# A change to a kernel

A Trainium2 kernel in Tile. Each change is traced through the code before it is run; then its result is given, and at the end why.

## The inputs

From the reference program:

~~~python
D_MODEL = 1024
BATCH = 1
SEQ = 256
DEPTH = 2
D_FF = 2816
A_CHUNK = 128
A_GROUPS = 4
A_GROUP_DIM = 128
A_WIDTH = A_GROUPS * A_GROUP_DIM
B_WINDOW = 128
B_Q_HEADS = 8
B_KV_HEADS = 2
B_HEAD_DIM = 64
B_Q_PER_KV = B_Q_HEADS // B_KV_HEADS
B_WIDTH = B_Q_HEADS * B_HEAD_DIM
B_KV_WIDTH = B_KV_HEADS * B_HEAD_DIM
C_CHUNK = 128
C_HEADS = 4
C_QK_DIM = 128
C_V_DIM = 256
C_QK_WIDTH = C_HEADS * C_QK_DIM
C_V_WIDTH = C_HEADS * C_V_DIM
SPLIT_SIZES = (A_WIDTH, A_WIDTH,
               B_WIDTH, B_KV_WIDTH, B_KV_WIDTH,
               C_QK_WIDTH, C_QK_WIDTH, C_V_WIDTH, C_V_WIDTH,
               3 * D_MODEL)
IN_WIDTH = sum(SPLIT_SIZES)
NORM_EPS = 1e-6
GN_EPS = 1e-5
kernel_name = "hybrid_gmlp_swa_retention_macaron"
_first_inputs = setup_inputs
_narrow_inputs = setup_inputs
~~~

The reference program's inputs, by name, type and shape:

~~~text
x: float32 [1, 256, 1024]
ffn1_norm: float32 [2, 1024]
ffn1_w_in: float32 [2, 1024, 5632]
ffn1_w_out: float32 [2, 2816, 1024]
mix_norm: float32 [2, 1024]
w_in: float32 [2, 1024, 7936]
b_gate: float32 [2, 3072]
gmlp_v_norm: float32 [2, 512]
gmlp_w_s: float32 [2, 4, 128, 128]
gmlp_b_s: float32 [2, 4, 128]
attn_sinks: float32 [2, 8]
ret_gn: float32 [2, 1024]
w_branch_a: float32 [2, 512, 1024]
w_branch_b: float32 [2, 512, 1024]
w_branch_c: float32 [2, 1024, 1024]
w_out: float32 [2, 1024, 1024]
ffn2_norm: float32 [2, 1024]
ffn2_w_in: float32 [2, 1024, 5632]
ffn2_w_out: float32 [2, 2816, 1024]
final_norm: float32 [1024]
~~~

## The kernel

This version passes the check below.

~~~python
from contextlib import ExitStack
import numpy as np
import concourse.bass as bass
import concourse.tile as tile
from concourse import mybir
from concourse._compat import with_exitstack
F32 = mybir.dt.float32
F32R = mybir.dt.float32r
AF = mybir.ActivationFunctionType
ALU = mybir.AluOpType
AX = mybir.AxisListType
P = 128
D = 1024
T = 256
L = 2
DFF = 2816
KD = D // P
KF = DFF // P
NORM_EPS = 1e-6
GN_EPS = 1e-5
A_U, A_V, B_Q, B_K, B_V = 0, 512, 1024, 1536, 1664
C_Q, C_K, C_V, C_G, GATE = 1792, 2304, 2816, 3840, 4864
UNIT = 1024
CHUNK = 2
WAIT = 1
STEPS = 1
NEG = -1.0e30
V_N1, V_NM, V_N2, V_BG, V_GN, V_LEN = 0, 8, 16, 24, 48, 56
K_DIST, K_DEC, K_QW, K_KW, K_LEN = 0, 256, 768, 1280, 1284
LAST = [(0, 512), (512, 256), (768, 256)]
@with_exitstack
def trunk(ctx: ExitStack, tc: tile.TileContext, xt, wst, vecs, rows, fin, wsp, consts, out):
    nc = tc.nc
    n_units = wst.shape[0] * CHUNK
    cp = ctx.enter_context(tc.tile_pool(name="cp", bufs=1))
    xp = ctx.enter_context(tc.tile_pool(name="xp", bufs=1))
    rawp = ctx.enter_context(tc.tile_pool(name="rawp", bufs=3))
    wp = ctx.enter_context(tc.tile_pool(name="wp", bufs=4))
    big = ctx.enter_context(tc.tile_pool(name="big", bufs=9))
    low = ctx.enter_context(tc.tile_pool(name="low", bufs=5))
    tmp = ctx.enter_context(tc.tile_pool(name="tmp", bufs=2))
    sml = ctx.enter_context(tc.tile_pool(name="sml", bufs=4))
    psa = ctx.enter_context(tc.tile_pool(name="psa", bufs=3, space=bass.MemoryType.PSUM))
    psb = ctx.enter_context(tc.tile_pool(name="psb", bufs=2, space=bass.MemoryType.PSUM))
    def t8(name, shape=(P, 8, T), dt=F32):
        return big.tile(list(shape), dt, tag="t8", name=name)
    def t4(name, shape, dt=F32):
        return low.tile(list(shape), dt, tag="t4", name=name)
    def halves(name, src):
        t = t4(name, (P, 2, 512), F32R)
        nc.scalar.copy(t[:, 0], src)
        nc.vector.tensor_tensor(t[:, 1], src, t[:, 0].bitcast(F32), ALU.subtract)
        return t
    def mm3(o, a, b, start, stop):
        mm(o, a[0], b[0], start, False)
        mm(o, a[0], b[1], False, False)
        mm(o, a[1], b[0], False, stop)
    def tm(name, shape=(P, 2, T), dt=F32):
        return tmp.tile(list(shape), dt, tag="tm", name=name)
    def ps(name, shape=(P, 512)):
        return psb.tile(list(shape), F32, tag="ps", name=name)
    class Split:
        def __init__(self, name, n, pool=None):
            if pool is None:
                self.tiles = [t8(f"{name}{i}", (P, 4, 2, T), F32R) for i in range((n + 3) // 4)]
                self.per = 4
            else:
                self.tiles = [pool.tile([P, n, 2, T], F32R, tag="xs", name=name)]
                self.per = n
        def both(self, k):
            return self.tiles[k // self.per][:, k % self.per]
        def part(self, k, i, n=1):
            k0 = k % self.per
            t = self.tiles[k // self.per]
            return t[:, k0, i, :] if n == 1 else t[:, k0 : k0 + n, i, :]
        def put(self, k, n, src):
            hi = self.part(k, 0, n)
            nc.scalar.copy(hi, src)
            nc.vector.tensor_tensor(self.part(k, 1, n), src, hi.bitcast(F32), ALU.subtract)
    side = []
    def start(gen):
        side.append(gen)
    def tick():
        left = STEPS
        for g in list(side):
            try:
                if next(g) is not WAIT:
                    left -= 1
                    if left == 0:
                        return
            except StopIteration:
                side.remove(g)
    def finish(gen):
        if gen in side:
            side.remove(gen)
            for _ in gen:
                pass
    state = {"unit": 0, "raw": None, "at": UNIT, "hi": None, "lo": None}
    def unit():
        u = state["unit"]
        if u:
            tick()
        state["unit"] += 1
        pieces = 2 if u == 0 else 1
        if u % CHUNK == 0 and u:
            raw = rawp.tile([P, CHUNK, UNIT], F32, tag="raw", name=f"raw{u}")
            nc.sync.dma_start(raw, wst[u // CHUNK].rearrange("p (a b) -> p a b", a=CHUNK))
            state["raw"] = raw
        src = state["raw"][:, u % CHUNK, :]
        hi = wp.tile([P, UNIT], F32R, tag="hi", name=f"whi{u}")
        lo = wp.tile([P, UNIT], F32R, tag="lo", name=f"wlo{u}")
        w = UNIT // pieces
        for i in range(pieces):
            sl = slice(i * w, (i + 1) * w)
            nc.scalar.copy(hi[:, sl], src[:, sl])
            nc.vector.tensor_tensor(lo[:, sl], src[:, sl], hi[:, sl].bitcast(F32), ALU.subtract)
            if u == 0:
                take_first(i)
        state.update(hi=hi, lo=lo, at=0)
    def weights(width):
        if state["at"] == UNIT:
            unit()
        a = state["at"]
        state["at"] = a + width
        return state["hi"][:, a : a + width], state["lo"][:, a : a + width]
    def mm(o, a, b, start, stop):
        nc.tensor.matmul(o, a, b, start=start, stop=stop, skip_group_check=True)
    def feat(name, nk, xs, paired=True):
        ac = psa.tile([P, 2, 2, T], F32, tag="acc", name=name)
        for k in range(nk):
            hi, lo = weights(2 * P)
            for c in range(2):
                if paired:
                    mm(ac[:, c], hi[:, c * P : (c + 1) * P], xs.both(k), k == 0, False)
                else:
                    for i in range(2):
                        mm(ac[:, c, 0, :], hi[:, c * P : (c + 1) * P], xs.part(k, i), k == 0 and i == 0, False)
                mm(ac[:, c, 0, :], lo[:, c * P : (c + 1) * P], xs.part(k, 0), False, k == nk - 1)
        return ac
    def join(out_ap, ac):
        nc.scalar.copy(out_ap, ac[:, :, 1, :])
        nc.vector.tensor_tensor(out_ap, ac[:, :, 0, :], out_ap, ALU.add)
    def toks(name, nk, xs, width, apart=0):
        if apart:
            ac = [ps(f"{name}{s}") for s in range(2)]
        else:
            t = psa.tile([P, 2, 512], F32, tag="acc", name=name)
            ac = [t[:, s] for s in range(2)]
        def add(k, s, hi, lo):
            a, b = [xs.part(k, i)[:, s * P : (s + 1) * P] for i in range(2)]
            o = ac[s][:, 0:width]
            mm(o, a, hi, k == 0, False)
            mm(o, b, hi, False, False)
            mm(o, a, lo, False, k == nk - 1)
        for k in range(nk - apart):
            w = weights(width)
            for s in range(2):
                add(k, s, *w)
        ends = [(k, weights(width)) for k in range(nk - apart, nk)]
        for s in range(2):
            for k, w in ends:
                add(k, s, *w)
        return ac
    vec = cp.tile([P, L * V_LEN], F32, name="vec")
    nc.scalar.dma_start(vec, vecs)
    xT = xp.tile([P, KD, T], F32, name="xT")
    raw = rawp.tile([P, CHUNK, UNIT], F32, tag="raw", name="raw0")
    state["raw"] = raw
    for x0, x1, w0, w1 in ((0, 2, 0, 512), (2, 4, 512, 1024), (4, 8, 1024, 2048)):
        nc.sync.dma_start(xT[:, x0:x1, :], xt[:, x0:x1, :])
        nc.sync.dma_start(raw.rearrange("p a b -> p (a b)")[:, w0:w1], wst[0][:, w0:w1])
    con = cp.tile([P, K_LEN], F32, name="con")
    ones = cp.tile([P, 1], F32, name="ones")
    nc.vector.memset(ones, 1.0)
    nhalf = cp.tile([P, 2], F32, name="nhalf")
    nc.vector.memset(nhalf, -0.5)
    ident = cp.tile([P, P], F32, name="ident")
    nc.gpsimd.memset(ident, 1.0)
    nc.gpsimd.affine_select(
        ident, ident, pattern=[[-1, P]], compare_op=ALU.is_equal, fill=0.0, base=0, channel_multiplier=1
    )
    keys = cp.tile([P, 2, 2, T], F32R, name="keys")
    vals = cp.tile([P, 2, 2, 2, P], F32R, name="vals")
    zero = tm("zero", (P, 512))
    nc.gpsimd.memset(zero, 0.0)
    for i in range(2):
        nc.vector.tensor_copy(keys[:, i].rearrange("p a b -> p (a b)"), zero)
        nc.vector.tensor_copy(vals[:, i].rearrange("p a b c -> p (a b c)"), zero)
    def vcol(l, at, c):
        i = l * V_LEN + at + c
        return vec[:, i : i + 1]
    class Norm:
        def __init__(self, l, at, name):
            self.l, self.at, self.name = l, at, name
            self.xs = Split(f"xs{name}", KD, xp)
            self.sq = sml.tile([P, 2, T], F32, tag="sq", bufs=1, name=f"sq{name}")
            self.rb = self.rt = None
        def take(self, c):
            g = vcol(self.l, self.at, c)
            hi = self.xs.part(c, 0)
            nc.scalar.activation(hi, xT[:, c, :], AF.Copy, scale=g)
            nc.vector.scalar_tensor_tensor(
                self.xs.part(c, 1), xT[:, c, :], g, hi.bitcast(F32), ALU.mult, ALU.subtract
            )
        def square(self, c):
            xv = xT[:, c : c + 2, :]
            if c == 0:
                nc.scalar.activation(self.sq, xv, AF.Square)
            else:
                s = tm(f"s{self.name}_{c}")
                nc.scalar.activation(s, xv, AF.Square)
                nc.vector.tensor_tensor(self.sq, self.sq, s, ALU.add)
        def steps(self, wait=1):
            for _ in range(wait):
                yield WAIT
            n = self.name
            p1 = ps(f"ms{n}")
            for s in range(2):
                for j in range(2):
                    mm(p1[:, s : s + 1], self.sq[:, j, s * P : (s + 1) * P], ones, j == 0, j == 1)
            ms = sml.tile([P, 2], F32, tag="ms", name=f"msb{n}")
            nc.vector.tensor_scalar(ms, p1[:, 0:2], 1.0 / D, NORM_EPS, ALU.mult, ALU.add)
            rt = sml.tile([P, 2], F32, tag="rt", name=f"rt{n}")
            nc.gpsimd.tensor_tensor(rt, ms, nhalf, ALU.pow)
            yield
            p2 = ps(f"rb{n}")
            for s in range(2):
                mm(p2[:, s * P : (s + 1) * P], rt[:, s : s + 1].to_broadcast([P, P]), ident, True, True)
            rb = sml.tile([P, T], F32, tag="rb", bufs=2, name=f"rbs{n}")
            nc.vector.tensor_copy(rb, p2[:, 0:T])
            self.rb, self.rt = rb, rt
    def wide(rb):
        return rb[:, None, :].to_broadcast([P, 2, T])
    def ffn_in(st):
        n = st.name
        norm = st.steps()
        start(norm)
        h = Split(f"h{n}", KF)
        s2 = None
        for f in range(KF):
            if f % 2 == 0:
                s2 = tmp.tile([P, 2, 2, T], F32, tag="s2", name=f"s2{n}{f}")
            ac = feat(f"f{n}{f}", KD, st.xs)
            join(s2[:, f % 2], ac)
            if f % 2 == 0:
                continue
            finish(norm)
            a, b = s2[:, :, 0, :], s2[:, :, 1, :]
            nc.vector.tensor_tensor(a, a, wide(st.rb), ALU.mult)
            nc.scalar.activation(a, a, AF.Silu)
            nc.vector.tensor_tensor(a, a, b, ALU.mult)
            h.put(f - 1, 2, a)
        return h
    def ffn(st, nxt):
        n = st.name
        h = ffn_in(st)
        rh = sml.tile([P, T], F32, tag="rh", name=f"rh{n}", bufs=1)
        nc.vector.tensor_scalar(rh, st.rb, 0.5, None, ALU.mult)
        for c in range(0, KD, 2):
            ac = feat(f"o{n}{c}", KF, h)
            t = tm(f"ot{n}{c}")
            join(t, ac)
            nc.vector.tensor_tensor(t, t, wide(rh), ALU.mult)
            nc.vector.tensor_tensor(xT[:, c : c + 2, :], xT[:, c : c + 2, :], t, ALU.add)
            nxt.take(c)
            nxt.take(c + 1)
            nxt.square(c)
    def ffn_last(st):
        gain = t8("gain", (P, D))
        nc.sync.dma_start(gain, fin)
        y = t8("y", (P, 2, D))
        def turn():
            yield
            for s in range(2):
                for q in range(2):
                    yield
                    p = ps(f"xt{s}{q}")
                    for j in range(4):
                        nc.tensor.transpose(
                            p[:, j * P : (j + 1) * P], xT[:, 4 * q + j, s * P : (s + 1) * P], ident
                        )
                    nc.scalar.copy(y[:, s, q * 512 : (q + 1) * 512], p)
        turning = turn()
        start(turning)
        h = ffn_in(st)
        finish(turning)
        rh = sml.tile([P, 2], F32, tag="rs", name="rhl")
        nc.vector.tensor_scalar(rh, st.rt, 0.5, None, ALU.mult)
        cuts = LAST
        ss = sml.tile([P, 2, 4], F32, tag="ss", name="ssl")
        for i, (c0, w) in enumerate(cuts):
            ac = toks(f"ol{i}", KF, h, w, apart=8 if i == 2 else 0)
            for s in range(2):
                v = y[:, s, c0 : c0 + w]
                nc.vector.scalar_tensor_tensor(v, ac[s][:, 0:w], rh[:, s : s + 1], v, ALU.mult, ALU.add)
                q = tm(f"ql{i}{s}", (P, w))
                nc.scalar.activation(q, v, AF.Square, accum_out=ss[:, s, i : i + 1])
                if i == 0:
                    nc.gpsimd.tensor_tensor(v, v, gain[:, c0 : c0 + w], ALU.mult)
                elif i == 1:
                    nc.vector.tensor_tensor(v, v, gain[:, c0 : c0 + w], ALU.mult)
                    nc.vector.tensor_tensor(
                        ss[:, s, 3:4], ss[:, s, 0:1], ss[:, s, 1:2], ALU.add
                    )
        for s in range(2):
            r = sml.tile([P, 1], F32, tag="fr", name=f"fr{s}")
            nc.vector.tensor_tensor(r, ss[:, s, 2:3], ss[:, s, 3:4], ALU.add)
            nc.vector.tensor_scalar(r, r, 1.0 / D, NORM_EPS, ALU.mult, ALU.add)
            nc.gpsimd.tensor_tensor(r, r, nhalf[:, 0:1], ALU.pow)
            v = y[:, s, 768:1024]
            nc.vector.scalar_tensor_tensor(v, v, r, gain[:, 768:1024], ALU.mult, ALU.mult)
            nc.scalar.mul(y[:, s, 0:384], y[:, s, 0:384], r)
            nc.vector.tensor_scalar(y[:, s, 384:768], y[:, s, 384:768], r, None, ALU.mult)
            (nc.sync if s else nc.scalar).dma_start(out[s * P : (s + 1) * P, :], y[:, s, :])
    def layer_rows(l):
        both = t8(f"row{l}", (P, 2048))
        row, ws = both[:, 0:1032], both[:, 1536:2048].rearrange("p (g t) -> p g t", g=4)
        if l == 0:
            nc.sync.dma_start(con, consts)
        nc.sync.dma_start(row, rows[l])
        nc.sync.dma_start(ws, wsp[l])
        nc.gpsimd.affine_select(
            ws, ws, pattern=[[0, 4], [1, P]], compare_op=ALU.is_ge, fill=0.0,
            base=0, channel_multiplier=-1,
        )
        return row, ws
    def mixer(l, st, nxt):
        xs = st.xs
        row, ws = layer_rows(l)
        vn_row, bs_row, sink = row[:, 0:512], row[:, 512:1024], row[:, 1024:1032]
        norm = st.steps()
        start(norm)
        have = set()
        def scaled(name, nk, dst, scale=None):
            for c in range(0, dst.shape[1], 2):
                d = dst[:, c : c + 2, :]
                join(d, feat(f"{name}{c}", nk, xs))
                finish(norm)
                if scale is None:
                    nc.vector.tensor_tensor(d, d, wide(st.rb), ALU.mult)
                else:
                    nc.vector.scalar_tensor_tensor(d, d, scale, wide(st.rb), ALU.mult, ALU.mult)
                yield c
        qk = t8(f"cqk{l}")
        cq, ck = qk[:, 0:4, :], qk[:, 4:8, :]
        cv = [t8(f"cv{l}{i}", (P, 2, 1024), F32R) for i in range(2)]
        on = t8(f"on{l}", (P, 2, 1024))
        def retention():
            dec = con[:, K_DEC : K_DEC + 512].rearrange("p (h t) -> p h t", h=4)
            sd = []
            for ci in range(2):
                yield
                p = ps(f"cs{l}{ci}", (P, 4, P))
                for h in range(4):
                    mm(p[:, h, :], ck[:, h, ci * P : (ci + 1) * P], cq[:, h, ci * P : (ci + 1) * P], True, True)
                s = tm(f"sd{l}{ci}", (P, 4, P))
                nc.vector.tensor_tensor(s, p, dec, ALU.mult)
                sd.append(halves(f"sp{l}{ci}", s.rearrange("p h t -> p (h t)")))
            yield
            p = ps(f"kt{l}", (P, 4, P))
            for h in range(4):
                nc.tensor.transpose(p[:, h, :], ck[:, h, 0:P], ident)
            kt = tm(f"kt{l}", (P, 4, P))
            kw = con[:, K_KW : K_KW + 4]
            nc.vector.tensor_tensor(kt, p, kw[:, :, None].to_broadcast([P, 4, P]), ALU.mult)
            kt = halves(f"kp{l}", kt.rearrange("p h t -> p (h t)"))
            qw = tm(f"qw{l}", (P, 4, P))
            nc.vector.tensor_tensor(
                qw, cq[:, :, P:T], con[:, K_QW : K_QW + 512].rearrange("p (h t) -> p h t", h=4), ALU.mult
            )
            qw = halves(f"qp{l}", qw.rearrange("p h t -> p (h t)"))
            S = t8(f"S{l}", (P, 2, 2, 2, T), F32R)
            def at(t, h):
                return [t[:, i, h * P : (h + 1) * P] for i in range(2)]
            def values(ci, h):
                return [c[:, ci, h * T : (h + 1) * T] for c in cv]
            while "cv" not in have:
                yield WAIT
            for i in range(2):
                yield
                p = ps(f"kv{l}{i}", (P, 2, T))
                for j in range(2):
                    h = 2 * i + j
                    mm3(p[:, j, :], at(kt, h), values(0, h), True, True)
                nc.scalar.copy(S[:, i, 0], p)
                nc.vector.tensor_tensor(S[:, i, 1], p, S[:, i, 0].bitcast(F32), ALU.subtract)
            for ci in range(2):
                for i in range(2):
                    yield
                    p = ps(f"co{l}{ci}{i}", (P, 2, T))
                    for j in range(2):
                        h = 2 * i + j
                        mm3(p[:, j, :], at(sd[ci], h), values(ci, h), True, ci == 0)
                        if ci == 1:
                            mm3(p[:, j, :], at(qw, h), [S[:, i, a, j] for a in range(2)], False, True)
                    mv = sml.tile([P, 2, 2], F32, tag="mv", name=f"mv{l}{ci}{i}")
                    for j in range(2):
                        stt = sml.tile([P, 6], F32, tag="st", name=f"st{l}{ci}{i}{j}")
                        nc.vector.bn_stats(stt, p[:, j, :])
                        nc.vector.bn_aggr(mv[:, j, :], stt)
                    rs = sml.tile([P, 2], F32, tag="rs", name=f"rs{l}{ci}{i}")
                    nc.vector.tensor_scalar(rs, mv[:, :, 1], GN_EPS, None, ALU.add)
                    nc.gpsimd.tensor_tensor(rs, rs, nhalf, ALU.pow)
                    nb = sml.tile([P, 2], F32, tag="nb", name=f"nb{l}{ci}{i}")
                    nc.vector.scalar_tensor_tensor(nb, mv[:, :, 0], -1.0, rs, ALU.mult, ALU.mult)
                    for j in range(2):
                        h = 2 * i + j
                        nc.scalar.activation(
                            on[:, ci, h * T : (h + 1) * T], p[:, j, :], AF.Identity,
                            scale=rs[:, j : j + 1], bias=nb[:, j : j + 1],
                        )
        for _ in scaled(f"cq{l}", KD, cq):
            pass
        for _ in scaled(f"ck{l}", KD, ck, float(P) ** -0.5):
            pass
        ret = retention()
        start(ret)
        for b in range(2):
            o = toks(f"cv{l}{b}", KD, xs, 512)
            for s in range(2):
                hi, lo = [c[:, s, b * 512 : (b + 1) * 512] for c in cv]
                r = st.rt[:, s : s + 1]
                nc.scalar.activation(hi, o[s], AF.Copy, scale=r)
                nc.vector.scalar_tensor_tensor(lo, o[s], r, hi.bitcast(F32), ALU.mult, ALU.subtract)
        have.add("cv")
        bqs = Split(f"bqs{l}", 4)
        for c in (0, 2):
            bq = tm(f"bq{l}{c}")
            for _ in scaled(f"bq{l}{c}", KD, bq, 0.125):
                pass
            bqs.put(c, 2, bq)
        bk = tm(f"bk{l}", (P, 2, P))
        o = toks(f"bkv{l}", KD, xs, T)
        for s in range(2):
            r = st.rt[:, s : s + 1]
            nc.scalar.activation(bk[:, s, :], o[s][:, 0:P], AF.Copy, scale=r)
            for g in range(2):
                v = o[s][:, P + g * 64 : P + (g + 1) * 64]
                hi, lo = [vals[:, i, s, g, g * 64 : (g + 1) * 64] for i in range(2)]
                nc.scalar.activation(hi, v, AF.Copy, scale=r)
                nc.vector.scalar_tensor_tensor(lo, v, r, hi.bitcast(F32), ALU.mult, ALU.subtract)
        bs = Split(f"bs{l}", 4)
        def attention():
            yield
            p = ps(f"bk{l}")
            for s in range(2):
                nc.tensor.transpose(p[:, s * P : (s + 1) * P], bk[:, s, :], ident)
            for g in range(2):
                rows_g = slice(g * 64, (g + 1) * 64)
                hi = keys[rows_g, 0, g, :]
                nc.scalar.copy(hi, p[rows_g, 0:T])
                nc.vector.tensor_tensor(keys[rows_g, 1, g, :], p[rows_g, 0:T], hi.bitcast(F32), ALU.subtract)
            dist = con[:, K_DIST : K_DIST + T]
            for blk in range(2):
                w = P if blk == 0 else T
                d = dist[:, T - w : T]
                sc = (t8 if blk else t4)(f"sc{l}{blk}", (P, 8, w))
                for c in range(4):
                    yield
                    p = ps(f"bs{l}{blk}{c}", (P, 2, w))
                    q = [bqs.part(c, i)[:, blk * P : (blk + 1) * P] for i in range(2)]
                    mm3(p, q, [keys[:, i, :, 0:w] for i in range(2)], True, True)
                    for g in range(2):
                        h = 4 * g + c
                        nc.vector.scalar_tensor_tensor(
                            sc[:, h, :], d, 2.0 ** -(h + 1), p[:, g, :], ALU.mult, ALU.add
                        )
                m = sml.tile([P, 8], F32, tag="m", name=f"m{l}{blk}")
                nc.vector.tensor_reduce(m, sc, AX.X, ALU.max)
                nc.vector.tensor_tensor(m, m, sink, ALU.max)
                e = sml.tile([P, 8], F32, tag="e", name=f"e{l}{blk}")
                nc.vector.tensor_tensor(e, sink, m, ALU.subtract)
                nc.scalar.activation(e, e, AF.Exp)
                nm = sml.tile([P, 8], F32, tag="nm", name=f"nm{l}{blk}")
                nc.vector.tensor_scalar(nm, m, -1.0, None, ALU.mult)
                su = sml.tile([P, 8], F32, tag="su", name=f"su{l}{blk}")
                for h in range(8):
                    nc.scalar.activation(
                        sc[:, h, :], sc[:, h, :], AF.Exp, bias=nm[:, h : h + 1], accum_out=su[:, h : h + 1]
                    )
                yield WAIT
                yield WAIT
                nc.vector.tensor_tensor(su, su, e, ALU.add)
                nc.vector.reciprocal(su, su)
                for h in range(8):
                    nc.scalar.mul(sc[:, h, :], sc[:, h, :], su[:, h : h + 1])
                yield WAIT
                po = ps(f"po{l}{blk}", (P, 4, P))
                last = None
                for g in range(2):
                    for kb in range(w // P):
                        yield
                        p = ps(f"pt{l}{blk}{g}{kb}", (P, 4, P))
                        for c in range(4):
                            nc.tensor.transpose(p[:, c, :], sc[:, 4 * g + c, kb * P : (kb + 1) * P], ident)
                        pt = halves(f"pT{l}{blk}{g}{kb}", p.rearrange("p c k -> p (c k)"))
                        if last:
                            mm3(*last)
                        last = (
                            po,
                            [vals[:, i, kb, g] for i in range(2)],
                            [pt[:, i] for i in range(2)],
                            g + kb == 0, g == 1 and kb == w // P - 1,
                        )
                yield
                mm3(*last)
                hi = bs.tiles[0][:, :, 0, blk * P : (blk + 1) * P]
                lo = bs.tiles[0][:, :, 1, blk * P : (blk + 1) * P]
                nc.scalar.copy(hi, po)
                nc.vector.tensor_tensor(lo, po, hi.bitcast(F32), ALU.subtract)
        att = attention()
        start(att)
        vn = []
        o = toks(f"av{l}", KD, xs, 512)
        for s in range(2):
            vg = t4(f"vg{l}{s}", (P, 512))
            nc.scalar.activation(vg, o[s], AF.Gelu_apprx_tanh, scale=st.rt[:, s : s + 1])
            sq = tm(f"vq{l}{s}", (P, 512))
            ss = sml.tile([P, 1], F32, tag="fr", name=f"ss{l}{s}")
            nc.scalar.activation(sq, vg, AF.Square, accum_out=ss)
            nc.vector.tensor_scalar(ss, ss, 1.0 / 512, NORM_EPS, ALU.mult, ALU.add)
            nc.gpsimd.tensor_tensor(ss, ss, nhalf[:, 0:1], ALU.pow)
            nc.vector.scalar_tensor_tensor(vg, vg, ss, vn_row, ALU.mult, ALU.mult)
            vn.append(vg)
        au = t4(f"au{l}", (P, 4, T))
        for c in scaled(f"au{l}", KD, au):
            nc.scalar.activation(au[:, c : c + 2, :], au[:, c : c + 2, :], AF.Gelu_apprx_tanh)
        as_ = Split(f"as{l}", 4)
        def spatial():
            for i in range(2):
                yield
                p = ps(f"sp{l}{i}", (P, 2, 2, P))
                for j in range(2):
                    g = 2 * i + j
                    for s in range(2):
                        mm(p[:, j, s, :], vn[s][:, g * P : (g + 1) * P], ws[:, g, :], True, True)
                t = tm(f"at{l}{i}", (P, 2, 2, P))
                for j in range(2):
                    g = 2 * i + j
                    b = bs_row[:, g * P : (g + 1) * P]
                    nc.vector.tensor_tensor(
                        t[:, j], p[:, j], b[:, None, :].to_broadcast([P, 2, P]), ALU.add
                    )
                t = t.rearrange("p a b c -> p a (b c)")
                nc.vector.tensor_tensor(t, t, au[:, 2 * i : 2 * i + 2, :], ALU.mult)
                as_.put(2 * i, 2, t)
        spat = spatial()
        start(spat)
        cg = t8(f"cg{l}")
        cs = Split(f"cs{l}", KD)
        def gated(c):
            yield
            p = ps(f"ct{l}{c}", (P, 2, T))
            for j in range(2):
                f = c + j
                for ci in range(2):
                    nc.tensor.transpose(
                        p[:, j, ci * P : (ci + 1) * P], on[:, ci, f * P : (f + 1) * P], ident
                    )
            t = tm(f"cx{l}{c}")
            for j in range(2):
                f = c + j
                nc.vector.scalar_tensor_tensor(
                    t[:, j, :], p[:, j, :], vcol(l, V_GN, f), cg[:, f, :], ALU.mult, ALU.mult
                )
            cs.put(c, 2, t)
        ctg = []
        for c in scaled(f"cg{l}", KD, cg):
            nc.scalar.activation(cg[:, c : c + 2, :], cg[:, c : c + 2, :], AF.Silu)
            finish(ret)
            g = gated(c)
            start(g)
            ctg.append(g)
        gates = []
        for br in range(3):
            gt = t8(f"g{l}{br}")
            for c in scaled(f"g{l}{br}", KD, gt):
                for j in range(2):
                    nc.scalar.activation(
                        gt[:, c + j, :], gt[:, c + j, :], AF.Sigmoid,
                        bias=vcol(l, V_BG, 8 * br + c + j),
                    )
            gates.append(gt)
        for g in (*ctg, spat, att):
            finish(g)
        ms = Split(f"ms{l}", KD)
        for c in range(0, KD, 2):
            m = tmp.tile([P, 2, T], F32, tag="s2", name=f"m{l}{c}")
            join(m, feat(f"yc{l}{c}", KD, cs))
            nc.vector.tensor_tensor(m, m, gates[2][:, c : c + 2, :], ALU.mult)
            for br, ys in ((0, as_), (1, bs)):
                t = tm(f"yt{br}{l}{c}")
                ac = feat(f"y{br}{l}{c}", 4, ys, paired=False)
                nc.vector.tensor_tensor(t, ac[:, :, 0, :], gates[br][:, c : c + 2, :], ALU.mult)
                nc.vector.tensor_tensor(m, m, t, ALU.add)
            ms.put(c, 2, m)
        for c in range(0, KD, 2):
            ac = feat(f"mo{l}{c}", KD, ms)
            xv = xT[:, c : c + 2, :]
            nc.vector.tensor_tensor(xv, ac[:, :, 0, :], xv, ALU.add)
            nc.vector.tensor_tensor(xv, ac[:, :, 1, :], xv, ALU.add)
            nxt.take(c)
            nxt.take(c + 1)
            nxt.square(c)
    st = Norm(0, V_N1, "a0")
    def take_first(i):
        for c in ((0, 1), (2, 3, 4, 5, 6, 7))[i]:
            st.take(c)
    def squares():
        for c in range(0, KD, 2):
            st.square(c)
        yield
    start(squares())
    for l in range(L):
        nxt = Norm(l, V_NM, f"b{l}")
        ffn(st, nxt)
        st, nxt = nxt, Norm(l, V_N2, f"c{l}")
        mixer(l, st, nxt)
        st = nxt
        if l + 1 < L:
            nxt = Norm(l + 1, V_N1, f"a{l + 1}")
            ffn(st, nxt)
            st = nxt
    ffn_last(st)
    assert state["unit"] == n_units
def _consts():
    f = np.float32
    k = np.zeros((P, K_LEN), f)
    d = (np.arange(P)[:, None] + P - np.arange(T)[None, :]).astype(f)
    k[:, K_DIST : K_DIST + T] = np.where((d >= 0) & (d < P), -d, f(NEG * 256))
    lg = np.log(f(1) - np.exp2(f(-5) - np.arange(4, dtype=f)), dtype=f)
    i = np.arange(P, dtype=f)
    dd = i[None, :] - i[:, None]
    dec = np.where(dd[None] >= 0, np.exp(lg[:, None, None] * np.maximum(dd, f(0))[None], dtype=f), f(0))
    k[:, K_DEC : K_DEC + 512] = dec.transpose(1, 0, 2).reshape(P, 512)
    k[:, K_QW : K_QW + 512] = np.exp(lg[:, None] * (i[None, :] + f(1)), dtype=f).reshape(1, 512)
    k[:, K_KW : K_KW + 4] = np.exp(lg[None, :] * (f(P - 1) - i)[:, None], dtype=f)
    return k
def _stream(x):
    blocks = []
    def add(w, cols):
        kc = w.shape[0] // P
        b = w.reshape(kc, P, w.shape[1])[:, :, cols].transpose(1, 0, 2)
        blocks.append(b.reshape(P, -1))
    def ffn(wi, wo, cuts):
        for f in range(KF):
            a = np.arange(f * P, (f + 1) * P)
            add(wi, np.concatenate([a, DFF + a]))
        for b, n in cuts:
            add(wo, slice(b, b + n))
    def run(w, at, n, step=T):
        for b in range(at, at + n, step):
            add(w, slice(b, b + step))
    quarters = [(b, T) for b in range(0, D, T)]
    for l in range(L):
        ffn(x["ffn1_w_in"][l], x["ffn1_w_out"][l], quarters)
        w = x["w_in"][l]
        run(w, C_Q, 512)
        run(w, C_K, 512)
        run(w, C_V, 1024, 512)
        q = (B_Q + np.arange(512).reshape(2, 4, 64).transpose(1, 0, 2)).reshape(-1)
        add(w, q[:T])
        add(w, q[T:])
        run(w, B_K, 256)
        run(w, A_V, 512, 512)
        run(w, A_U, 512)
        run(w, C_G, 1024)
        run(w, GATE, 3 * D)
        wb = x["w_branch_b"][l].reshape(2, 4, 64, D).transpose(1, 0, 2, 3).reshape(512, D)
        for b in range(0, D, T):
            for w in (x["w_branch_c"][l], x["w_branch_a"][l], wb):
                run(w, b, T)
        run(x["w_out"][l], 0, D)
        ffn(x["ffn2_w_in"][l], x["ffn2_w_out"][l], quarters if l + 1 < L else LAST)
    total = sum(b.shape[1] for b in blocks)
    step = CHUNK * UNIT
    wst = np.empty((total // step, P, step), np.float32)
    at = 0
    for b in blocks:
        done = 0
        while done < b.shape[1]:
            c, o = divmod(at, step)
            n = min(step - o, b.shape[1] - done)
            wst[c, :, o : o + n] = b[:, done : done + n]
            at += n
            done += n
    return wst
def kernel(**inputs):
    import concourse.bacc as bacc
    from concourse.bass_utils import run_bass_kernel_spmd as run
    x = {k: np.asarray(v) for k, v in inputs.items()}
    def cols(v):
        return v.reshape(-1, P).T
    vecs = [
        cols(x[n][l])
        for l in range(L)
        for n in ("ffn1_norm", "mix_norm", "ffn2_norm", "b_gate", "ret_gn")
    ]
    rows = np.stack(
        [
            np.broadcast_to(
                np.concatenate([x["gmlp_v_norm"][l], x["gmlp_b_s"][l].reshape(-1), x["attn_sinks"][l]]),
                (P, 1032),
            )
            for l in range(L)
        ]
    )
    arrays = {
        "in_x": x["x"][0].T.reshape(KD, P, T).transpose(1, 0, 2),
        "in_w": _stream(x),
        "in_vecs": np.concatenate(vecs, axis=1),
        "in_rows": rows,
        "in_fin": np.broadcast_to(x["final_norm"], (P, D)),
        "in_ws": x["gmlp_w_s"].transpose(0, 3, 1, 2),
        "in_consts": _consts(),
    }
    arrays = {k: np.ascontiguousarray(v) for k, v in arrays.items()}
    nc = bacc.Bacc("TRN2", target_bir_lowering=False, num_devices=1)
    args = [
        nc.dram_tensor(k, v.shape, mybir.dt.from_np(v.dtype), kind="ExternalInput").ap()
        for k, v in arrays.items()
    ]
    args.append(nc.dram_tensor("out_0", (T, D), F32, kind="ExternalOutput").ap())
    with tile.TileContext(nc, schedule_with_timeline_sim=True) as tc:
        trunk(tc, *args)
    r = run(nc, [arrays], core_ids=[0])
    return np.asarray(r.results[0]["out_0"]).reshape(1, T, D)
~~~

## The check

Each version is built for the chip and then run in the instruction-level simulator with its race detector on. The run must end, and the outputs must be finite and agree with the reference within bounds. A version can fail by a data race, a semaphore race, a deadlock, NaN or inf, wrong values, a read of memory that it has not written, or a refusal by the build. The simulator fills memory that was never written with NaN and refuses most reads of bytes that still belong to an earlier tile. Tile gives a tile its slot at its first write; tiles of one tag take their slots in the order in which the code first writes them, while other ready work may be reordered; a deadlock over slots is found when the kernel is built.

## Change 1, to the kernel above

~~~diff
--- before.py
+++ after.py
@@ -23,7 +23,7 @@
 UNIT = 1024
 CHUNK = 2
 WAIT = 1
-STEPS = 1
+STEPS = 2
 NEG = -1.0e30
 V_N1, V_NM, V_N2, V_BG, V_GN, V_LEN = 0, 8, 16, 24, 48, 56
 K_DIST, K_DEC, K_QW, K_KW, K_LEN = 0, 256, 768, 1280, 1284
@@ -341,88 +341,6 @@
                 else:
                     nc.vector.scalar_tensor_tensor(d, d, scale, wide(st.rb), ALU.mult, ALU.mult)
                 yield c
-        qk = t8(f"cqk{l}")
-        cq, ck = qk[:, 0:4, :], qk[:, 4:8, :]
-        cv = [t8(f"cv{l}{i}", (P, 2, 1024), F32R) for i in range(2)]
-        on = t8(f"on{l}", (P, 2, 1024))
-        def retention():
-            dec = con[:, K_DEC : K_DEC + 512].rearrange("p (h t) -> p h t", h=4)
-            sd = []
-            for ci in range(2):
-                yield
-                p = ps(f"cs{l}{ci}", (P, 4, P))
-                for h in range(4):
-                    mm(p[:, h, :], ck[:, h, ci * P : (ci + 1) * P], cq[:, h, ci * P : (ci + 1) * P], True, True)
-                s = tm(f"sd{l}{ci}", (P, 4, P))
-                nc.vector.tensor_tensor(s, p, dec, ALU.mult)
-                sd.append(halves(f"sp{l}{ci}", s.rearrange("p h t -> p (h t)")))
-            yield
-            p = ps(f"kt{l}", (P, 4, P))
-            for h in range(4):
-                nc.tensor.transpose(p[:, h, :], ck[:, h, 0:P], ident)
-            kt = tm(f"kt{l}", (P, 4, P))
-            kw = con[:, K_KW : K_KW + 4]
-            nc.vector.tensor_tensor(kt, p, kw[:, :, None].to_broadcast([P, 4, P]), ALU.mult)
-            kt = halves(f"kp{l}", kt.rearrange("p h t -> p (h t)"))
-            qw = tm(f"qw{l}", (P, 4, P))
-            nc.vector.tensor_tensor(
-                qw, cq[:, :, P:T], con[:, K_QW : K_QW + 512].rearrange("p (h t) -> p h t", h=4), ALU.mult
-            )
-            qw = halves(f"qp{l}", qw.rearrange("p h t -> p (h t)"))
-            S = t8(f"S{l}", (P, 2, 2, 2, T), F32R)
-            def at(t, h):
-                return [t[:, i, h * P : (h + 1) * P] for i in range(2)]
-            def values(ci, h):
-                return [c[:, ci, h * T : (h + 1) * T] for c in cv]
-            while "cv" not in have:
-                yield WAIT
-            for i in range(2):
-                yield
-                p = ps(f"kv{l}{i}", (P, 2, T))
-                for j in range(2):
-                    h = 2 * i + j
-                    mm3(p[:, j, :], at(kt, h), values(0, h), True, True)
-                nc.scalar.copy(S[:, i, 0], p)
-                nc.vector.tensor_tensor(S[:, i, 1], p, S[:, i, 0].bitcast(F32), ALU.subtract)
-            for ci in range(2):
-                for i in range(2):
-                    yield
-                    p = ps(f"co{l}{ci}{i}", (P, 2, T))
-                    for j in range(2):
-                        h = 2 * i + j
-                        mm3(p[:, j, :], at(sd[ci], h), values(ci, h), True, ci == 0)
-                        if ci == 1:
-                            mm3(p[:, j, :], at(qw, h), [S[:, i, a, j] for a in range(2)], False, True)
-                    mv = sml.tile([P, 2, 2], F32, tag="mv", name=f"mv{l}{ci}{i}")
-                    for j in range(2):
-                        stt = sml.tile([P, 6], F32, tag="st", name=f"st{l}{ci}{i}{j}")
-                        nc.vector.bn_stats(stt, p[:, j, :])
-                        nc.vector.bn_aggr(mv[:, j, :], stt)
-                    rs = sml.tile([P, 2], F32, tag="rs", name=f"rs{l}{ci}{i}")
-                    nc.vector.tensor_scalar(rs, mv[:, :, 1], GN_EPS, None, ALU.add)
-                    nc.gpsimd.tensor_tensor(rs, rs, nhalf, ALU.pow)
-                    nb = sml.tile([P, 2], F32, tag="nb", name=f"nb{l}{ci}{i}")
-                    nc.vector.scalar_tensor_tensor(nb, mv[:, :, 0], -1.0, rs, ALU.mult, ALU.mult)
-                    for j in range(2):
-                        h = 2 * i + j
-                        nc.scalar.activation(
-                            on[:, ci, h * T : (h + 1) * T], p[:, j, :], AF.Identity,
-                            scale=rs[:, j : j + 1], bias=nb[:, j : j + 1],
-                        )
-        for _ in scaled(f"cq{l}", KD, cq):
-            pass
-        for _ in scaled(f"ck{l}", KD, ck, float(P) ** -0.5):
-            pass
-        ret = retention()
-        start(ret)
-        for b in range(2):
-            o = toks(f"cv{l}{b}", KD, xs, 512)
-            for s in range(2):
-                hi, lo = [c[:, s, b * 512 : (b + 1) * 512] for c in cv]
-                r = st.rt[:, s : s + 1]
-                nc.scalar.activation(hi, o[s], AF.Copy, scale=r)
-                nc.vector.scalar_tensor_tensor(lo, o[s], r, hi.bitcast(F32), ALU.mult, ALU.subtract)
-        have.add("cv")
         bqs = Split(f"bqs{l}", 4)
         for c in (0, 2):
             bq = tm(f"bq{l}{c}")
@@ -510,6 +428,88 @@
                 nc.vector.tensor_tensor(lo, po, hi.bitcast(F32), ALU.subtract)
         att = attention()
         start(att)
+        qk = t8(f"cqk{l}")
+        cq, ck = qk[:, 0:4, :], qk[:, 4:8, :]
+        cv = [t8(f"cv{l}{i}", (P, 2, 1024), F32R) for i in range(2)]
+        on = t8(f"on{l}", (P, 2, 1024))
+        def retention():
+            dec = con[:, K_DEC : K_DEC + 512].rearrange("p (h t) -> p h t", h=4)
+            sd = []
+            for ci in range(2):
+                yield
+                p = ps(f"cs{l}{ci}", (P, 4, P))
+                for h in range(4):
+                    mm(p[:, h, :], ck[:, h, ci * P : (ci + 1) * P], cq[:, h, ci * P : (ci + 1) * P], True, True)
+                s = tm(f"sd{l}{ci}", (P, 4, P))
+                nc.vector.tensor_tensor(s, p, dec, ALU.mult)
+                sd.append(halves(f"sp{l}{ci}", s.rearrange("p h t -> p (h t)")))
+            yield
+            p = ps(f"kt{l}", (P, 4, P))
+            for h in range(4):
+                nc.tensor.transpose(p[:, h, :], ck[:, h, 0:P], ident)
+            kt = tm(f"kt{l}", (P, 4, P))
+            kw = con[:, K_KW : K_KW + 4]
+            nc.vector.tensor_tensor(kt, p, kw[:, :, None].to_broadcast([P, 4, P]), ALU.mult)
+            kt = halves(f"kp{l}", kt.rearrange("p h t -> p (h t)"))
+            qw = tm(f"qw{l}", (P, 4, P))
+            nc.vector.tensor_tensor(
+                qw, cq[:, :, P:T], con[:, K_QW : K_QW + 512].rearrange("p (h t) -> p h t", h=4), ALU.mult
+            )
+            qw = halves(f"qp{l}", qw.rearrange("p h t -> p (h t)"))
+            S = t8(f"S{l}", (P, 2, 2, 2, T), F32R)
+            def at(t, h):
+                return [t[:, i, h * P : (h + 1) * P] for i in range(2)]
+            def values(ci, h):
+                return [c[:, ci, h * T : (h + 1) * T] for c in cv]
+            while "cv" not in have:
+                yield WAIT
+            for i in range(2):
+                yield
+                p = ps(f"kv{l}{i}", (P, 2, T))
+                for j in range(2):
+                    h = 2 * i + j
+                    mm3(p[:, j, :], at(kt, h), values(0, h), True, True)
+                nc.scalar.copy(S[:, i, 0], p)
+                nc.vector.tensor_tensor(S[:, i, 1], p, S[:, i, 0].bitcast(F32), ALU.subtract)
+            for ci in range(2):
+                for i in range(2):
+                    yield
+                    p = ps(f"co{l}{ci}{i}", (P, 2, T))
+                    for j in range(2):
+                        h = 2 * i + j
+                        mm3(p[:, j, :], at(sd[ci], h), values(ci, h), True, ci == 0)
+                        if ci == 1:
+                            mm3(p[:, j, :], at(qw, h), [S[:, i, a, j] for a in range(2)], False, True)
+                    mv = sml.tile([P, 2, 2], F32, tag="mv", name=f"mv{l}{ci}{i}")
+                    for j in range(2):
+                        stt = sml.tile([P, 6], F32, tag="st", name=f"st{l}{ci}{i}{j}")
+                        nc.vector.bn_stats(stt, p[:, j, :])
+                        nc.vector.bn_aggr(mv[:, j, :], stt)
+                    rs = sml.tile([P, 2], F32, tag="rs", name=f"rs{l}{ci}{i}")
+                    nc.vector.tensor_scalar(rs, mv[:, :, 1], GN_EPS, None, ALU.add)
+                    nc.gpsimd.tensor_tensor(rs, rs, nhalf, ALU.pow)
+                    nb = sml.tile([P, 2], F32, tag="nb", name=f"nb{l}{ci}{i}")
+                    nc.vector.scalar_tensor_tensor(nb, mv[:, :, 0], -1.0, rs, ALU.mult, ALU.mult)
+                    for j in range(2):
+                        h = 2 * i + j
+                        nc.scalar.activation(
+                            on[:, ci, h * T : (h + 1) * T], p[:, j, :], AF.Identity,
+                            scale=rs[:, j : j + 1], bias=nb[:, j : j + 1],
+                        )
+        for _ in scaled(f"cq{l}", KD, cq):
+            pass
+        for _ in scaled(f"ck{l}", KD, ck, float(P) ** -0.5):
+            pass
+        ret = retention()
+        start(ret)
+        for b in range(2):
+            o = toks(f"cv{l}{b}", KD, xs, 512)
+            for s in range(2):
+                hi, lo = [c[:, s, b * 512 : (b + 1) * 512] for c in cv]
+                r = st.rt[:, s : s + 1]
+                nc.scalar.activation(hi, o[s], AF.Copy, scale=r)
+                nc.vector.scalar_tensor_tensor(lo, o[s], r, hi.bitcast(F32), ALU.mult, ALU.subtract)
+        have.add("cv")
         vn = []
         o = toks(f"av{l}", KD, xs, 512)
         for s in range(2):
@@ -655,13 +655,13 @@
     for l in range(L):
         ffn(x["ffn1_w_in"][l], x["ffn1_w_out"][l], quarters)
         w = x["w_in"][l]
-        run(w, C_Q, 512)
-        run(w, C_K, 512)
-        run(w, C_V, 1024, 512)
         q = (B_Q + np.arange(512).reshape(2, 4, 64).transpose(1, 0, 2)).reshape(-1)
         add(w, q[:T])
         add(w, q[T:])
         run(w, B_K, 256)
+        run(w, C_Q, 512)
+        run(w, C_K, 512)
+        run(w, C_V, 1024, 512)
         run(w, A_V, 512, 512)
         run(w, A_U, 512)
         run(w, C_G, 1024)
~~~

### Trace

1. Hunks in order.
 - `STEPS = 2`: `tick` lets two side generators make a real step per weight unit.
 - The retention block (`qk`, `cv`, `on`, `ret`, the cq/ck/cv products) leaves the front of `mixer`. Tags touched are t8, t4, tm, ps and acc.
 - The same block returns after `start(att)`, before `av`.
 - `_stream` now adds both q blocks and `B_K` before `C_Q`, `C_K`, `C_V`.

2. Does the weight stream match? The code consumes bq0, bq2, bkv, cq, ck, cv, av, au, cg. `_stream` emits q[:T], q[T:], B_K, C_Q, C_K, C_V, A_V, A_U, C_G. Widths agree, and every block is whole units (2, 2, 2, 4, 4, 8, 4, 4, 8). Closed.

3. Are `st.rb` and `st.rt` ready for their new first readers? bq0 goes through `scaled`, whose `finish(norm)` precedes the multiply, and bkv follows that. Closed.

4. t8 has 9 slots. By blk 1 the mixer may hold row, bqs, cqk, cv0, cv1, on, bs, sc1 and S, which is nine. `cg` comes later, when bqs and others can end. No failure is shown here.

5. Ticks, counted from `start(att)`. cq and ck take 8 units, so att makes steps 1 to 8: transpose and keys at 2, four scores at 3 to 6 (sc0 in t4), WAITs, scaling at 8. Then `start(ret)`, and `side` is [att, ret].
 - Tick 9: att reaches its first pt yield; ret reaches its first yield.
 - Tick 10: att pT(g0); ret cs0 and sp0.
 - Tick 11: att pT(g1), po gets the g0 product; ret cs1 and sp1.
 - Tick 12: att finishes po; ret kt, kp, qp, then waits on `"cv" not in have`.

6. Does t4 (5 slots) suffice there? Written order is sc0, pT0, sp0, pT1, sp1, kp, qp. The first five fit. sc0, pT0 and pT1 are released by blk 0's end, so kp and qp get slots. In ps, po holds one slot while cs1 uses the other, after pt1 is copied. Closed; sp0, sp1, kp, qp remain.

7. Ticks 13 to 16 (rest of cv): att's blk 1 scores into sc1, a t8 tile; ret WAITs. Then `have.add("cv")`. The four units of av are:
 - Tick 17: att WAIT; ret leaves its while loop and reaches the kv0 yield.
 - Tick 18: att scaling; ret kv0.
 - Tick 19: att reaches its pt yield; ret kv1, the last read of kp.
 - Tick 20: att pt(g0,kb0) and pT20; ret co(0,0).
 t4 now holds sp0, sp1, qp, pT20. sp0 is still needed: co(0,1) reads `at(sd[ci], h)` with ci = 0.

8. Next in code order, `vg = t4(...)` runs twice. vg0 takes the fifth slot and vg1 must wait. Both vg tiles are last read in `spatial`, which starts later still.

9. Tick 21 (first unit of au), att first: `p = ps(...)` for pt(g0,kb1), then `pt = halves(...)`, which is pT21 and comes behind vg1 in t4, then `mm3(*last)` opening po. After it, ret writes co(0,1) into a ps tile.
 Can vg1 be served? pt21 takes one ps slot and po the other. The product reading pT20 needs only po, so if it goes ahead, pT20 is released and vg1 takes that slot.

10. Can pT21 then be served? t4 holds sp0, sp1, qp, vg0, vg1, all five slots.
 - sp0 is released after co(0,1), which needs a ps slot.
 - sp1 and qp need co(1,*), later ps tiles.
 - vg0 and vg1 need the `spatial` ps tiles, later as well.
 `psb` has `bufs=2`. One slot is held by pt21, which is read only by `halves` and so by pT21. The other is held by po until the last att product, which also follows pT21. ps tiles are first written in code order (pt21, po, co(0,1)), so co(0,1) cannot pass. The cycle is pT21 → sp0's slot → co(0,1) → pt21's ps slot → pT21.

11. Could reordering open it? Engines may take other ready work, but order inside t4 and ps is fixed and every holder above needs one of the two blocked tags. If instead po's product is held back, pT20 stays and vg1 is stuck: no better. `finish(ret)` comes only in the cg loop, so it does not move co(0,1) ahead of pt21.

12. Remaining places. `keys` and `vals` are written before attention reads them. `tm` tiles are consumed within a step or just after, with no long holder among these. `on` is written before `gated`, thanks to `finish(ret)`. None precedes the cycle.

13. Forecast: the order and data are consistent, but running attention's blk 1 transposes together with retention's outputs and the two vg tiles exhausts t4 while po and pt21 fill ps. The cycle is there on every schedule in layer 0, so the build should report a slot deadlock.

Verdict before the run: it deadlocks (chance of passing: 5 in 100).

### Result

The version deadlocked.

~~~text
DeadlockException: Deadlock detected!
Tile co001_2574 (needed by I-2575, InstMatmult from kernel.py::127) is waiting for a slot of tag 'ps' of pool 'psb' (bufs=2); all of that tag's slots are held by po01_2472, pt0101_2563.
Tile pT0101_2568 (needed by I-2569, InstTensorCopy from kernel.py::51) is waiting for a slot of tag 't4' of pool 'low' (bufs=5); all of that tag's slots are held by qp0_2280, sp00_2204, sp01_2241, vg00_2545, vg01_2553.
Tile cg02_2831 (needed by I-2849, InstMatmult from kernel.py::127) is waiting for a slot of tag 'acc' of pool 'psa' (bufs=3); all of that tag's slots are held by au00_2562, au02_2679, cg00_2773.
Tile whi102_2959 (needed by I-2961, InstTensorCopy from kernel.py::115) is waiting for a slot of tag 'hi' of pool 'wp' (bufs=4); all of that tag's slots are held by whi100_2902, whi101_2932, whi98_2845, whi99_2875.
Tile raw108_3121 (needed by I-3122, InstDMACopy from kernel.py::107) is waiting for a slot of tag 'raw' of pool 'rawp' (bufs=3); all of that tag's slots are held by raw102_2957, raw104_3015, raw106_3073.
If the tiles on a line above must be live at the same time, raise bufs= for their tag or give some of them another tag.
  line 724, in kernel: with tile.TileContext(nc, schedule_with_timeline_sim=True) as tc:
~~~

## Trying a fix

Step 10 found this cycle: co001 is the output product awaiting ps behind po01 and pt0101; pT0101 awaits t4. Its holders vg00 and vg01 fill only 2048 of 4096 bytes each, so one shared tile frees the missing slot.

~~~diff
--- before.py
+++ after.py
@@ -512,7 +512,8 @@
         have.add("cv")
         vn = []
+        vgs = t4(f"vg{l}", (P, 2, 512))
         o = toks(f"av{l}", KD, xs, 512)
         for s in range(2):
-            vg = t4(f"vg{l}{s}", (P, 512))
+            vg = vgs[:, s]
             nc.scalar.activation(vg, o[s], AF.Gelu_apprx_tanh, scale=st.rt[:, s : s + 1])
             sq = tm(f"vq{l}{s}", (P, 512))
~~~

When pT0101 is due, t4 holds sp00, sp01, qp0, the shared vg tile and pT0100. The product into po01 frees pT0100, so pT0101 is written, pt0101 leaves ps, and co001 then frees sp00. Afterwards sp01, qp0, vg, one pT tile and au make five again, and pT0111 needs only pT0110's release. No bytes are added. That exact fit, and an untraced fault in t8 or layer 1, are the risk. Chance of passing: 88 in 100.

The patched version passed the check.

The run confirms that one slot fewer for the two vg tiles clears the reported deadlock, and that no other stops the build in either layer; it does not show which slots were held afterwards, and the patched version was not run on a chip. The patch cures the fault for the check. The moved block and `STEPS = 2` stay. It gives up separate release of the two vg halves, both of which `spatial` still reads in its last step.

## Why change 1 failed

The rule that decides the case comes from the stated slot rule: a tile gets its slot at its first write, in code order within a tag. A PSUM tile whose only reader must first write a new SBUF tile therefore keeps its bank for as long as that SBUF tag is full.

In the passing kernel retention started before the bq and bkv units, and one step per tick went to the older generator first, so its outputs were not interleaved with attention's blk 1 transposes.

On a chip. The build stops while the instructions are being ordered, so no program exists and nothing reaches a chip.

The trace in hindsight. The forecast was right, by the true cause. Steps 9 and 10 decided it. Step 1's list of tags leaves out the `sml` tags mv, st, rs and nb of the moved block, for which the message lists no wait. It also leaves out hi, lo and raw, which `weights` writes or reads; the listed waits of hi and raw stand behind cg02's wait for `acc`, and that one stands behind the `au` tile, which comes after pT0101 in t4. The result settles step 9's open branch: vg01 did get a slot, so the pT of kb 0 was released. Step 4 left the t8 total open; the message lists no t8 wait, and the patched version passed with `big` still at `bufs=9`.

To carry over. When a change makes the steps of two side generators interleave, list the live tiles of every tag they share at each tick, main-line tiles included, and look for a PSUM tile whose only reader needs a full SBUF tag while every holder of that tag can be released only after a later tile of that PSUM tag that can get no slot, or after a later tile of the full SBUF tag itself.
